# A change to a kernel

A Trainium2 kernel in raw Bass. Each change is traced through the code before it is run; then its result is given, and at the end why.

## The inputs

From the reference program:

~~~python
D_MODEL = 1024
BATCH = 1
SEQ = 512
DEPTH = 2
GRID_W = 64
CTX_LEN = 256
N_MIXERS = 2
RMS_EPS = 1e-6
RW_HEAD = 64
RW_WIDTH = D_MODEL
RW_HEADS = RW_WIDTH // RW_HEAD
W_LORA = 64
A_LORA = 64
RW_IN_COLS = 4 * RW_WIDTH + 2 * (W_LORA + A_LORA)
RW_MIX_COLS = 3 * RW_WIDTH + 2 * (W_LORA + A_LORA)
GN_EPS = 64e-5
DA_HEADS = 8
DA_HEAD = 64
DA_VHEAD = 2 * DA_HEAD
DA_QW = DA_HEADS * 2 * DA_HEAD
DA_VW = DA_HEADS * DA_VHEAD
DA_GW = DA_VW
DA_IN_COLS = 2 * DA_QW + DA_VW + DA_GW
SUBLN_EPS = 1e-5
ROPE_THETA = 10000.0
ROPE_FREQS = DA_HEAD // 4
Q_BLOCK = 128
N_A = (DEPTH + 1) // 2
N_B = DEPTH // 2
HEAD_DIM = 64
N_HEADS_MOBA = 6
N_HEADS_DIL = 6
N_HEADS_MEM = 4
D_MOBA = N_HEADS_MOBA * HEAD_DIM
D_DIL = N_HEADS_DIL * HEAD_DIM
D_MEM = N_HEADS_MEM * HEAD_DIM
D_MIX = D_MOBA + D_DIL + D_MEM
D_IN = 4 * D_MOBA + 4 * D_DIL + 2 * D_MEM
N_MEM = 256
MOBA_BLOCK = 256
MOBA_TOPK = 3
MOBA_Q_CHUNK = 32
DIL_PATTERNS = ((128, 1), (512, 4), (2048, 16))
EPS = 1e-6
def setup_inputs(seed=0):
    out = dict(first_inputs(seed))
    for name, value in second_inputs(seed + 1).items():
        if name != "x":
            out[name + "_2"] = value
    return out
def setup_inputs(seed=0):
    import zlib
    import numpy as np
    out = dict(_drawn_inputs(seed))
    spreads = {}
    factors = {'norm_g': 6.221,
     'rw_w2': 8.0,
     'rw_a0': 7.242,
     'rw_a2': 7.408,
     'rw_gn_g': 45.395,
     'rw_gn_b': 42.481,
     'da_qn': 8.0,
     'da_kn': 8.0,
     'da_lam': 8.0,
     'da_subln': 64.0,
     'mem_2': 2.775,
     'norm_g_2': 8.0,
     'mem_norm_g_2': 25.204,
     'qk_g_2': 8.0}
    for name, (base, spread) in spreads.items():
        noise = np.random.default_rng([zlib.crc32(name.encode()), seed]).standard_normal(out[name].shape)
        drawn = base * np.exp(spread * noise) if base else spread * noise
        out[name] = jnp.asarray(drawn.astype(out[name].dtype))
    for name, factor in factors.items():
        out[name] = (out[name] * factor).astype(out[name].dtype)
    return out
~~~

## The kernel

This version passes the check below. Parts that the changes do not touch are left out, as marked.

~~~python
from collections import Counter, namedtuple
from contextlib import ExitStack
import math
import numpy as np
import concourse.bass as bass
from concourse import mybir
ALU = mybir.AluOpType
ACT = mybir.ActivationFunctionType
F32 = mybir.dt.float32
F32R = mybir.dt.float32r
AX = mybir.AxisListType
NCTX, NLAT, NT = 256, 512, 768
SBUF_BASE, SBUF_BYTES = 16512, 212832
# ... lines 14 to 18 left out
for _name, _w in (("cs", 16), ("ada_b", 48), ("norm_g", 16), ("mu", 26), ("kk", 8), ("ka", 8), ("rk", 8),
                  ("gn_g", 8), ("gn_b", 8), ("a0", 16), ("w0", 16), ("qn", 1), ("kn", 1), ("subln", 1), ("ng2", 16),
# ... lines 21 to 57 left out
        before, upto = (s < q, s <= q) if d == 0 else (s > q, s >= q)
# ... lines 59 to 89 left out
NAMES = (
# ... lines 91 to 104 left out
    "nr_sq nr_mul nr_rq nr_rk nr_sin nr_cos nr_sum tok_t tok_c "
    "sc_mm sm_max sm_neg sm_exp sm_df tr_mm tr_a tr_v pv_mm pv_c pv_sq pv_n at_y yt_hi yt_lo x1_in mem_in out"
# ... lines 107 to 138 left out
        self.psum = ctx.enter_context(nc.psum_tensor("ps", [128, 8, 512], F32))
# ... lines 140 to 175 left out
class Weights:
    def __init__(self, K, c, name, plan):
        self.K, self.plan = K, plan
# ... lines 179 to 197 left out
    def split_hi(self, e, n):
        if n < len(self.plan):
# ... lines 200 to 202 left out
            e.activation(self.hi[:, n % 2], self.raw[:, n % 3], ACT.Copy).then_inc(self.K.s.w_hi, 1)
# ... lines 204 to 208 left out
def product_pe(K, e, W, n, x, cols, banks, free, ready=None):
# ... lines 210 to 234 left out
        for n, a, b, bank in parts:
# ... lines 236 to 247 left out
class Rstd:
    def __init__(self, K, name, times, sums=True):
        self.K = K
# ... lines 251 to 262 left out
    def act(self, e, i, m, r, eps, n):
# ... lines 264 to 268 left out
        e.activation(r, r, ACT.Exp, scale=-0.5).then_inc(self.exp, 1)
# ... lines 270 to 290 left out
class Norm:
    def __init__(self, K, c, name, tag, x, W, streams, A, B, hT, n, own, banks, like=None):
        s = K.s
        self.K, self.x, self.W, self.streams, self.A, self.B, self.hT, self.n, self.own = (
            K, x, W, streams, A, B, hT, n, own)
# ... lines 296 to 336 left out
    def act_root(self, e):
        e.wait_ge(self.ss, self.ss0 + 8)
        for j in range(len(self.cols)):
# ... lines 340 to 343 left out
            e.activation(r, r, ACT.Exp, scale=-0.5).then_inc(self.rs.exp, 1)
# ... lines 345 to 356 left out
    def act_modulate(self, e):
        for k in range(9):
# ... lines 359 to 364 left out
            if k != 1:
                z = max(k - 1, 0)
                e.wait_ge(self.K.s.nx_add, self.add0 + z + 1)
                e.activation(self.hT[0][:, z, 0:self.W], self.x[:, z, :], ACT.Copy).then_inc(self.hi, 1)
    def act_tail(self, e):
        e.wait_ge(self.ss, self.ss0 + 8)
        for j in range(len(self.cols)):
# ... lines 372 to 376 left out
            e.activation(r, r, ACT.Exp, scale=-0.5).then_inc(self.rs.exp, 1)
        for k in range(9):
            if k:
# ... lines 380 to 383 left out
                e.activation(self.hT[0][:, k - 1, 0:self.W], self.place(k - 1), ACT.Copy).then_inc(self.hi, 1)
# ... lines 385 to 390 left out
    def dve_tail(self, e, before=lambda: None):
# ... lines 392 to 416 left out
        self.K, self.layer, self.ring, self.mrow = K, layer, ring, mrow
# ... lines 418 to 439 left out
        K = self.K
# ... lines 441 to 444 left out
        K, AB = self.K, self.K.AB[:, self.layer]
# ... lines 446 to 452 left out
class Early(Modulation):
# ... lines 454 to 468 left out
    def act_row(self, e, c):
# ... lines 470 to 472 left out
        e.activation(self.mrow[:, c % 2, :], self.acc(c), ACT.Copy).then_inc(self.K.s.mod_row, 1)
    def pe_turn(self, e, c):
        K = self.K
# ... lines 476 to 484 left out
class Tiled(Modulation):
# ... lines 486 to 490 left out
    def act_row(self, e, c, src):
        e.wait_ge(self.K.s.mod_mm, self.mm0 + 4 * c + 4)
        e.activation(self.mrow[:, :], src, ACT.Copy).then_inc(self.K.s.mod_row, 1)
# ... lines 494 to 499 left out
class Mix:
    def __init__(self, K, c):
        self.K, T = K, K.T
# ... lines 503 to 534 left out
        K = self.K
# ... lines 536 to 544 left out
    def act_mix(self, e, n, m, mucol, dst, gp=None, bonus=0):
        K, s, i = self.K, self.K.s, m % 2
# ... lines 547 to 549 left out
        def sink(j, a, b):
# ... lines 551 to 553 left out
            elif j == 0:
                e.wait_ge(s.pad_zero, 6)
            o = 1 if a == 0 else 2
            e.activation(pad[:, a + o:b + o], K.psum[:, (2 * n + j) % 4, 0:b - a], ACT.Copy).then_inc(s.evac_a, 1)
# ... lines 558 to 565 left out
        for (a, b), o in zip(self.cols, (0, 1)):
            e.activation(dst[:, a:b], pad[:, a + o + 1:b + o + 1], ACT.Copy,
                         scale=self.omu[:, 0, mucol:mucol + 1]).then_inc(s.mix_own, 1)
    def dve_mix(self, e, n, m, mucol, dst):
        K, s, i = self.K, self.K.s, m % 2
# ... lines 571 to 594 left out
        K, s = self.K, self.K.s
# ... lines 596 to 621 left out
    @staticmethod
# ... lines 623 to 633 left out
        K, s = self.K, self.K.s
# ... lines 635 to 643 left out
        K, s = self.K, self.K.s
# ... lines 645 to 673 left out
        K, s = self.K, self.K.s
# ... lines 675 to 682 left out
    def act_post(self, e, gp):
        K, s, S9 = self.K, self.K.s, self.s9[gp % 2]
# ... lines 685 to 691 left out
        e.activation(S9[:, 7, :], k[:, :], ACT.Copy, scale=kk).then_inc(s.kk_raw, 1)
# ... lines 693 to 700 left out
        for d in range(2):
            e.wait_ge(s.cum_v, 3 * gp + 1 + 2 * d)
            K.exp_ln(e)
            e.activation(self.inverse(d), self.before(d)[0], ACT.Exp, scale=DECAY).then_inc(s.dec_a, 1)
            e.wait_ge(s.dec_a, 4 * gp + 2 * d + 1)
            e.activation(self.er[:, d], self.er[:, d], ACT.Exp, scale=-DECAY).then_inc(s.dec_a, 1)
        yield
        for x, (a, b) in enumerate(self.HALVES):
            for d in range(2):
                e.wait_ge(s.la_mm, 4 * gp + 2 * x + d + 1)
                K.table[0] = "sig"
                e.activation(S9[:, 3 * d, a:b], K.psum[:, 4 + d, 0:b - a], ACT.Sigmoid,
                             bias=K.Q("a0", 8 * d + gp, 1)).then_inc(s.a_sig, 1)
# ... lines 714 to 723 left out
    @staticmethod
# ... lines 725 to 727 left out
        K, s, u = self.K, self.K.s, gp % 2
# ... lines 729 to 734 left out
        K, s, u = self.K, self.K.s, gp % 2
# ... lines 736 to 797 left out
        K, s = self.K, self.K.s
# ... lines 799 to 822 left out
        K, s, u = self.K, self.K.s, gp % 2
# ... lines 824 to 827 left out
        K, s = self.K, self.K.s
# ... lines 829 to 853 left out
    def act_last(self, e):
        K, s, S9 = self.K, self.K.s, self.s9[1]
# ... lines 856 to 861 left out
        e.activation(S9[:, 7, :], k[:, :], ACT.Copy, scale=kk).then_inc(s.kk_raw, 1)
# ... lines 863 to 869 left out
        for d in range(2):
            e.wait_ge(s.cum_v, 22 + 2 * d)
            K.exp_ln(e)
            e.activation(self.inverse(d), self.before(d)[0], ACT.Exp, scale=DECAY).then_inc(s.dec_a, 1)
            e.wait_ge(s.dec_a, 29 + 2 * d)
            e.activation(self.er[:, d], self.er[:, d], ACT.Exp, scale=-DECAY).then_inc(s.dec_a, 1)
            yield
        for x, (a, b) in enumerate(self.HALVES):
            for d in range(2):
                e.wait_ge(s.la_mm, 28 + 2 * x + d + 1)
                K.table[0] = "sig"
                e.activation(S9[:, 3 * d, a:b], K.psum[:, 4 + d, 0:b - a], ACT.Sigmoid,
                             bias=K.Q("a0", 8 * d + 7, 1)).then_inc(s.a_sig, 1)
# ... lines 883 to 890 left out
        K, s, S9, k = self.K, self.K.s, self.s9[1], self.kb[1]
# ... lines 892 to 955 left out
        K, s = self.K, self.K.s
# ... lines 957 to 978 left out
        K = self.K
# ... lines 980 to 990 left out
        K, s = self.K, self.K.s
# ... lines 992 to 1006 left out
        K, s = self.K, self.K.s
# ... lines 1008 to 1033 left out
        K, s = self.K, self.K.s
# ... lines 1035 to 1053 left out
    def pool(self, e, fill):
# ... lines 1055 to 1060 left out
        for i in range(2):
            for cc in (0, 257, 770):
                e.memset(self.pads[i][:, cc:cc + 1], 0.0).then_inc(s.pad_zero, 1)
# ... lines 1064 to 1079 left out
class Scan:
    def __init__(self, K, c, mix):
        self.K = K
# ... lines 1083 to 1100 left out
        self.S = K.sb(c, "S", [2, 4, 64])
# ... lines 1102 to 1114 left out
        self.use, self.pp_use, self.ro_use, self.turn_use = [], {}, {}, {}
        n = Counter()
        for u in range(24):
            if self.turn(u) is not None:
                self.turn_use[u] = len(self.use)
                self.use.append((s.mod_out, self.mod.out0 + self.turn(u) + 1))
            self.pp_use[u] = len(self.use)
            for sem in (s.pp_a, s.pp_a, s.pp_v, s.pp_v):
                n[sem] += 1
                self.use.append((sem, n[sem]))
            for gp in self.read_with(u):
                self.ro_use[gp] = len(self.use)
                n[s.pp_v] += 1
                self.use.append((s.pp_v, n[s.pp_v]))
                self.use.append((s.ra_m, self.rs.done(2 * gp + 1)))
        self.iv = [(s.iv_mm0, s.iv_a0, s.iv_v0), (s.iv_mm1, s.iv_a1, s.iv_v1)]
    @staticmethod
    def turn(u):
        return u // 2 - 2 if u in range(4, 15, 2) else None
    @staticmethod
    def chunks(u):
        return range(2 * u - 4, 2 * u - 2) if 2 <= u < 14 else ()
    @staticmethod
# ... lines 1138 to 1140 left out
    @staticmethod
# ... lines 1142 to 1154 left out
        K, s, w, g, i = self.K, self.K.s, u % 2, u // 6, 6 - 2 * (u % 4)
# ... lines 1156 to 1175 left out
    def free(self, e, i):
        if i:
            e.wait_ge(*self.use[i - 1])
    def pe_prepare(self, e, u):
        K, s, ps, w = self.K, self.K.s, self.K.psum, u % 3
# ... lines 1181 to 1225 left out
    @staticmethod
    def both(d):
        return slice(d, d + 2)
    def act_prepare(self, e, u):
        s, ps, w, i = self.K.s, self.K.psum, u % 3, self.pp_use[u]
        both = ps[:, 0:2, :].rearrange("x k n -> x (k n)")
        if u >= 3:
            e.wait_ge(*self.iv_at(u - 3, mm=16))
        elif u == 2:
            e.wait_ge(s.st_sp, 96)
        e.wait_ge(s.pp_mm, i + 1)
        e.activation(self.BK[w][:, 2:4].rearrange("x n t -> x (n t)"), both, ACT.Copy).then_inc(s.pp_a, 1)
        yield
        e.wait_ge(s.pp_mm, i + 2)
        e.activation(self.vax[w][:].rearrange("x k q j t -> x (k q j t)"), both, ACT.Copy).then_inc(s.pp_a, 1)
# ... lines 1241 to 1250 left out
        s, ps, w, i = self.K.s, self.K.psum, u % 3, self.pp_use[u]
# ... lines 1252 to 1310 left out
    def pe_level(self, e, u, l, b):
        K, ps = self.K, self.K.psum
# ... lines 1313 to 1317 left out
        for d, q in QUADS:
            for c, h in TILES:
# ... lines 1320 to 1322 left out
                elif b == "p":
# ... lines 1324 to 1330 left out
        ps = self.K.psum
# ... lines 1332 to 1346 left out
    def pe_invert(self, e, u):
        K, s, ps, w = self.K, self.K.s, self.K.psum, u % 3
        x, mm = 2 + 2 * (u % 2), self.iv[u % 2][0]
        e.wait_ge(*self.use[self.pp_use[u] + 2])
# ... lines 1351 to 1379 left out
        e.wait_ge(*self.use[self.pp_use[u] + 1])
        e.wait_ge(*self.use[self.pp_use[u] + 3])
# ... lines 1382 to 1409 left out
        for d, c in QUADS:
            for p, j in TILES:
                e.matmul(ps[half(j), 6 + p, self.place(u, d, c)], self.vax[w][half(p), 0, 2 * d + c, j, :],
                         self.V[half(p), c, 0, blk64(2 * d + j)], start=(d, c) == (0, 0), stop=False,
                         skip_group_check=True)
            for p, j in TILES:
                m = e.matmul(ps[half(j), 6 + p, blk64(4 + 2 * d + c)], self.V[half(p), c, 1, blk64(2 * d + j)],
                             self.vax[w][half(p), 0, 2 * d + c, j, :], start=False, stop=False, skip_group_check=True)
        m.then_inc(mm, 1)
        yield
    def act_invert(self, e, u):
        s, ps = self.K.s, self.K.psum
# ... lines 1422 to 1427 left out
        e.activation(self.D1.rearrange("x q j t -> x (q j t)"), ps[:, x, :], ACT.Copy).then_inc(a, 1)
# ... lines 1429 to 1432 left out
        elif u == 1:
            e.wait_ge(s.st_sp, 96)
        for l in range(1, 5):
            e.wait_ge(*self.iv_at(u, mm=2 * l + 2))
            e.activation(self.DE[u % 2][:, 1 - l % 2, :, 0:256], banks[:, :, 0:256], ACT.Copy).then_inc(a, 1)
            yield
            e.wait_ge(*self.iv_at(u, mm=2 * l + 3))
            e.activation(self.DE[u % 2][:, 1 - l % 2, :, 256:512], banks[:, :, 256:512], ACT.Copy).then_inc(a, 1)
# ... lines 1441 to 1447 left out
        e.activation(self.E6[:, :, :], banks[:, :, 0:256], ACT.Copy).then_inc(a, 1)
# ... lines 1449 to 1452 left out
        e.activation(self.Z[:, :, :], banks, ACT.Copy).then_inc(a, 1)
# ... lines 1454 to 1457 left out
    def dve_invert(self, e, u):
        s, ps, w = self.K.s, self.K.psum, u % 3
# ... lines 1460 to 1471 left out
        for l in range(1, 6):
# ... lines 1473 to 1478 left out
            elif l == 1:
# ... lines 1480 to 1508 left out
    def pe_chain(self, e, u):
        s, ps = self.K.s, self.K.psum
        S = self.S
        e.wait_ge(*self.iv_at(u, mm=16))
        e.wait_ge(*self.iv_at(u, v=8))
        for h in range(2):
# ... lines 1515 to 1520 left out
            for d, p in QUADS:
                c = h if d == 0 else 1 - h
                for j in range(2):
                    e.matmul(ps[half(j), 6 + p, blk64(4 + 2 * d + c)], self.QG[half(j), u % 2, c, 1, 2 * p + d, :],
                             S[half(j), sc, 2 * p + d, :], start=False, stop=False, skip_group_check=True)
            for d, p in QUADS:
                c = h if d == 0 else 1 - h
                for j in range(2):
                    m = e.matmul(ps[half(j), 6 + p, self.place(u, d, c)], S[half(j), sc, 2 * p + d, :],
                                 self.QG[half(j), u % 2, c, 0, 2 * p + d, :], start=False, stop=h == 1,
                                 skip_group_check=True)
# ... lines 1532 to 1534 left out
        s, ps, S = self.K.s, self.K.psum, self.S
# ... lines 1536 to 1550 left out
    def dve_output(self, e, u):
# ... lines 1552 to 1555 left out
        if self.first(u, 0):
            if u == 0:
                e.wait_ge(self.mix.st_out[1], 384)
            if u >= 12 and u % 6 == 0:
                e.wait_ge(*self.use[self.ro_use[2 * (u // 6 - 2) + 1]])
# ... lines 1561 to 1570 left out
        K, s = self.K, self.K.s
# ... lines 1572 to 1588 left out
    def act_readout(self, e, gp):
        K, s = self.K, self.K.s
# ... lines 1591 to 1594 left out
        e.wait_ge(*self.use[i])
# ... lines 1596 to 1601 left out
        for j, (a, b) in enumerate(self.cols):
# ... lines 1603 to 1606 left out
            e.activation(rr[:, a:b], rr[:, a:b], ACT.Exp, scale=-0.5).then_inc(self.rs.exp, 1)
        yield
    def dve_readout(self, e, gp):
        K, s = self.K, self.K.s
# ... lines 1611 to 1627 left out
        K, s = self.K, self.K.s
# ... lines 1629 to 1689 left out
        K, s = self.K, self.K.s
# ... lines 1691 to 1721 left out
class Mid:
    def __init__(self, K, c, W, scan):
        self.K, self.W, self.scan, self.mod = K, W, scan, scan.mod
# ... lines 1725 to 1744 left out
        K, s, scan = self.K, self.K.s, self.scan
# ... lines 1746 to 1761 left out
    def pool(self, e):
        K, s = self.K, self.K.s
# ... lines 1764 to 1767 left out
        for k in range(6):
# ... lines 1769 to 1771 left out
            elif k == 3:
# ... lines 1773 to 1792 left out
    def act(self, e):
        K, s, rs = self.K, self.K.s, self.scan.rs
# ... lines 1795 to 1798 left out
        def high(a, b):
            for k in range(a, b):
                e.wait_ge(y_in[k % 4], 16 * (k // 4 + 1))
                e.activation(self.yT[0][:, k, :], self.yr[k % 4][:, :], ACT.Copy).then_inc(s.y_hi, 1)
        high(0, 4)
        for gp, (o, sq, rr, src, bg), bank in self.pairs():
# ... lines 1805 to 1809 left out
        for gp, (o, sq, rr, src, bg), bank in self.pairs():
            for j, (a, b) in enumerate(self.cols):
# ... lines 1812 to 1816 left out
                e.activation(rr[:, a:b], rr[:, a:b], ACT.Exp, scale=-0.5).then_inc(rs.exp, 1)
        for gp, (o, sq, rr, src, bg), bank in self.pairs():
            e.wait_ge(s.ro_v, 3 * gp - 15)
            e.activation(self.yT[0][:, gp, :], o, ACT.Copy).then_inc(s.y_hi, 1)
# ... lines 1821 to 1829 left out
        K, s, rs = self.K, self.K.s, self.scan.rs
        for gp, (o, sq, rr, src, bg), bank in self.pairs():
# ... lines 1832 to 1838 left out
        for gp, (o, sq, rr, src, bg), bank in self.pairs():
            for j, (a, b) in enumerate(self.cols):
                rs.dve_first(e, 2 * gp + j, K.psum[:, bank + j, 0:b - a], sq[:, a:b], rr[:, a:b], 64e-5, 64.0)
        for gp, (o, sq, rr, src, bg), bank in self.pairs():
# ... lines 1843 to 1865 left out
    @staticmethod
    def bank(k, j):
        return 2 + 2 * (k % 3) + j
    def pe_part(self, e, k, q0, q1):
        K, s, W = self.K, self.K.s, self.W
        (hi, lo), wh, wl = self.yT, W.hi[:, k % 2], W.lo[:, k % 2]
        e.wait_ge(s.w_lo, W.lo0 + k + 1)
        for j, (a, b) in enumerate(self.cols):
# ... lines 1874 to 1876 left out
            for q in range(q0, q1):
                if k == 0 and j == 0 and q < 6:
                    e.wait_ge(s.y_lo, q + 1)
                elif k == 0 and j == 0:
# ... lines 1881 to 1887 left out
        K, s = self.K, self.K.s
        e.wait_ge(s.ch_o, 24)
        for gp, (o, sq, rr, src, bg), bank in self.pairs():
# ... lines 1891 to 1895 left out
        for gp, (o, sq, rr, src, bg), bank in self.pairs():
# ... lines 1897 to 1910 left out
class Diff:
    def __init__(self, K, c, W, hT, x2, norm):
        self.K, self.W, self.hT, self.x2, self.norm = K, W, hT, x2, norm
# ... lines 1914 to 1922 left out
        self.st = [K.sb(c, f"st{i}", [8]) for i in range(3)]
        self.aT = two("aT", [6, 512])
# ... lines 1925 to 1927 left out
        self.c0 = {w: K.count(w, n) for w, n in (
            ("nr_sq", 24), ("nr_mul", 8), ("nr_rq", 512), ("nr_rk", 512), ("nr_sin", 16), ("nr_cos", 16), ("nr_sum", 16),
            ("tok_t", 16), ("tok_c", 16), ("sc_mm", 64), ("sm_max", 64), ("sm_neg", 64), ("sm_exp", 64),
            ("sm_df", 128), ("tr_mm", 64), ("tr_a", 32), ("tr_v", 32), ("pv_mm", 8), ("pv_c", 8), ("pv_sq", 8),
            ("pv_n", 8), ("at_y", 8), ("yt_hi", 8), ("yt_lo", 8))}
        self.use = []
        s = K.s
        for h in range(8):
            E = lambda i: (s.evac_a, self.ea0 + 6 * h + i)
            M = lambda i: (s.ra_m, self.ra.done(3 * h + i))
            t = lambda i: (s.tok_c, 2 * h + i)
            self.use += [E(1), E(2), M(0), E(3), E(4), M(1), M(2), E(5), E(6), t(1), t(2)]
        self.cols = {512: [(256, 768)], NT: spans(NT)}
    def take(self, e, i):
        if i >= 3:
            e.wait_ge(*self.use[i - 3])
# ... lines 1944 to 1949 left out
        K, s, psum = self.K, self.K.s, self.K.psum
# ... lines 1951 to 1962 left out
        bank = self.take(e, i + 2)
        for qt in range(4):
# ... lines 1965 to 1993 left out
    def act_project(self, e, h):
        K, s, psum = self.K, self.K.s, self.K.psum
        n, i, b = 8 + 4 * h, 11 * h, h % 2
        ev = self.ea0 + 6 * h
        def evac(out, bank, block, j):
            e.wait_ge(s.prod, self.W.prod(block, j))
            e.activation(out, psum[:, bank, 0:out.shape[-1]], ACT.Copy).then_inc(s.evac_a, 1)
        def square_evac(out, sq, bank, block, j, col):
# ... lines 2002 to 2004 left out
            e.activation(out, m, ACT.Copy, scale=col).then_inc(s.evac_a, 1)
# ... lines 2006 to 2008 left out
        if h >= 2:
            e.wait_ge(s.sc_mm, 8 * (h - 1))
# ... lines 2011 to 2021 left out
        if h >= 2:
            e.wait_ge(s.sm_exp, 8 * (h - 1))
# ... lines 2024 to 2039 left out
        if h >= 2:
            e.wait_ge(s.at_y, h - 1)
        e.wait_ge(s.prod, self.W.prod(n + 3, 0))
        K.table[0] = "silu"
# ... lines 2044 to 2053 left out
    def dve_project(self, e, h):
        K, s, psum = self.K, self.K.s, self.K.psum
# ... lines 2056 to 2083 left out
            self.ra.dve_rest(e, 3 * h + 1 + j, self.sq[1][:, a:c], self.R[1][:, a:c], 64.0)
        yield
        yield
        turned(k[:, 256:768], 1)
        scaled(k, self.R[1], 1, 2)
        yield
        if h >= 2:
            e.wait_ge(s.pv_mm, h - 1)
        for j, (a, c) in enumerate(((0, 4), (4, 6))):
            e.wait_ge(s.tok_t, 2 * h + j + 1)
            e.tensor_copy(self.vb[b][:, a:c, :], psum[:, (i + 9 + j) % 3, 0:128 * (c - a)].rearrange(
                "p (n c) -> p n c", c=128)).then_inc(s.tok_c, 1)
        yield
    def pool_project(self, e, h):
        s, b, n = self.K.s, h % 2, 8 + 4 * h
        q, k, cos = self.qb[b], self.kb[b], self.ac[:, 0:512]
        def turned(buf, z):
            e.wait_ge(*self.exchanged(h, z))
            e.tensor_tensor(buf, buf, cos, ALU.mult).then_inc(s.nr_cos, 1)
        if h:
            self.W.split_lo(e, n + 1)
        yield
        yield
        self.W.split_lo(e, n + 2)
        yield
        yield
        yield
        turned(q[:, :], 0)
        self.W.split_lo(e, n + 3)
        yield
        yield
        yield
        turned(k[:, 256:768], 1)
# ... lines 2117 to 2135 stand in the diff
                e.wait_ge(s.sm_df, 4 * z + 4)
                if qt == 0 and h:
                    e.wait_ge(s.rb_m, self.rb.done(h - 1))
                elif qt:
                    e.wait_ge(s.tr_v, z)
            else:
                e.wait_ge(s.tr_a, z + 1)
            for n in range(n0, n1):
                m = e.transpose(psum[:, 3, 128 * (n - n0):128 * (n - n0) + 128],
                                self.p[0][z % 3][:, 128 * n:128 * n + 128], K.ident)
            m.then_inc(s.tr_mm, 1)
        e.wait_ge(s.nr_mul, h + 1)
        scores(0)
        yield
        if h:
            self.pe_end(e, h - 1)
        scores(1)
        yield
        for qt in range(4):
            if qt:
                turn(qt - 1, 4, 6)
            if qt < 2:
# ... lines 2158 to 2166 stand in the diff
        for n in range(6):
            m = e.matmul(psum[:, 3, :], v[:, n, :], self.aT[b][:, n, :], start=n == 0, stop=n == 5)
        m.then_inc(s.pv_mm, 1)
        yield
    def pe_end(self, e, h):
        K, s = self.K, self.K.s
        e.wait_ge(s.pv_sq, h + 1)
        self.rb.pe(e, h, K.psum[:, 3, :], K.ones, self.sq[2][:, :])
    def act_attend(self, e, h):
        K, s, psum, b = self.K, self.K.s, self.K.psum, h % 2
        def scores(qt):
            z = 4 * h + qt
            st = self.st[z % 3]
            for cc in range(2):
                K.exp_ln(e)
# ... lines 2182 to 2189 stand in the diff
        if h:
            self.act_end(e, h - 1)
        scores(1)
        yield
        for qt in range(4):
            if qt < 2:
                scores(qt + 2)
            yield
            if qt == 0 and h >= 2:
                e.wait_ge(s.pv_mm, h - 1)
            e.wait_ge(s.tr_mm, 2 * (4 * h + qt) + 1)
            e.activation(self.aT[b][:, 0:4, 128 * qt:128 * qt + 128],
                         psum[:, 3, :].rearrange("p (n c) -> p n c", c=128), ACT.Copy).then_inc(s.tr_a, 1)
# ... lines 2203 to 2209 stand in the diff
        e.activation(self.sq[2][:, :], self.x2[:, h, :], ACT.Square).then_inc(s.pv_sq, 1)
        yield
    def act_end(self, e, h):
        self.rb.act(e, h, self.K.psum[:, 3, :], self.R[2][:, :], 1e-5, 128.0)
    def dve_attend(self, e, h):
        K, s, psum, b = self.K, self.K.s, self.K.psum, h % 2
        def scores(qt):
            z = 4 * h + qt
# ... lines 2218 to 2226 stand in the diff
                                ALU.mult, ALU.mult).then_inc(s.sm_neg, 1)
        def differ(qt):
            z = 4 * h + qt
            st, p0, p1 = self.st[z % 3], self.p[0][z % 3], self.p[1][z % 3]
            e.wait_ge(s.sm_exp, 2 * z + 2)
            e.reciprocal(st[:, 4:6], st[:, 2:4]).then_inc(s.sm_df, 1)
            e.wait_ge(s.sm_df, 4 * z + 1)
            e.tensor_scalar(st[:, 5:6], st[:, 5:6], K.sm[:, 67:68], None, ALU.mult).then_inc(s.sm_df, 1)
            e.wait_ge(s.sm_df, 4 * z + 2)
            e.tensor_scalar(p1[:, :], p1[:, :], st[:, 5:6], None, ALU.mult).then_inc(s.sm_df, 1)
            e.wait_ge(s.sm_df, 4 * z + 3)
            e.scalar_tensor_tensor(out=p0[:, :], in0=p0[:, :], scalar=st[:, 4:5], in1=p1[:, :], op0=ALU.mult,
                                   op1=ALU.add).then_inc(s.sm_df, 1)
        def turn(qt):
            z = 4 * h + qt
            e.wait_ge(s.tr_mm, 2 * z + 2)
            e.tensor_copy(self.aT[b][:, 4:6, 128 * qt:128 * qt + 128],
                          psum[:, 3, 0:256].rearrange("p (n c) -> p n c", c=128)).then_inc(s.tr_v, 1)
        scores(0)
        yield
        if h:
            self.dve_sums(e, h - 1)
        scores(1)
        yield
        for qt in range(4):
            if qt == 1 and h >= 2:
                e.wait_ge(s.pv_mm, h - 1)
            differ(qt)
            if qt:
                turn(qt - 1)
            if qt == 0 and h:
                self.dve_end(e, h - 1)
# ... lines 2259 to 2266 left out
    def dve_end(self, e, h):
        K, s = self.K, self.K.s
        self.rb.dve_rest(e, h, self.sq[2][:, :], self.R[2][:, :], 128.0)
        e.wait_ge(s.rb_r, self.rb.done(h))
        e.scalar_tensor_tensor(out=self.x2[:, h, :], in0=self.x2[:, h, :], scalar=K.sm[:, 68:69],
# ... lines 2272 to 2279 left out
    def pool_end(self, e, h):
# ... lines 2281 to 2283 left out
        e.tensor_tensor(self.x2[:, h, :], self.x2[:, h, :], self.gb[h % 2][:, :], ALU.mult).then_inc(s.at_y, 1)
    def act_split(self, e, h):
        s = self.K.s
        e.wait_ge(s.prod, self.W.used(39))
        e.wait_ge(s.at_y, h + 1)
        e.activation(self.hT[0][:, h, 0:512], self.x2[:, h, :], ACT.Copy).then_inc(s.yt_hi, 1)
    def pool_split(self, e, h):
        s = self.K.s
        e.wait_ge(s.yt_hi, h + 1)
        e.tensor_tensor(self.hT[1][:, h, 0:512], self.x2[:, h, :], self.hT[0][:, h, 0:512].bitcast(F32),
# ... lines 2294 to 2306 left out
        K, s = self.K, self.K.s
# ... lines 2308 to 2315 left out
        K, s = self.K, self.K.s
        self.together(lambda h: self.pe_project(e, h), lambda h: self.pe_attend(e, h), lambda h: self.pe_end(e, h),
                      lambda h: None)
    def act(self, e):
        K, s = self.K, self.K.s
        e.wait_ge(s.lam_v, 4)
        K.exp_ln(e)
        e.activation(K.sm[:, 64:66], K.sm[:, 64:66], ACT.Exp).then_inc(s.lam_e, 1)
        self.together(lambda h: self.act_project(e, h), lambda h: self.act_attend(e, h), lambda h: self.act_end(e, h),
                      lambda h: self.act_split(e, h))
    def dve(self, e):
        K, s = self.K, self.K.s
        sm, lv = K.sm, K.Q("lam")
        for i in range(2):
# ... lines 2330 to 2334 left out
            e.reduce_sum(sm[:, 64 + i:65 + i], sm[:, 0:64], AX.X).then_inc(s.lam_v, 1)
# ... lines 2336 to 2350 left out
class Second:
    def __init__(self, K, c, W, x2, diff):
        self.K, self.W, self.x2, self.diff = K, W, x2, diff
# ... lines 2354 to 2358 left out
        with ExitStack() as cl:
            self.mem = [K.sb(cl, "mem0", [8, 256], at=diff.end), K.sb(cl, "mem1", [8, 256])]
            for l in range(2):
                A = lambda k, s, l=l: K.Q("ng2", 8 * l + k, 1)
                Am = lambda k, s, l=l: K.Q("mng2", 8 * l + k, 1)
                self.nx.append(Norm(K, cl, "nx", "n", x2, 512, [(0, 512, 0)], A, None, self.hT, 3, False, (6,),
# ... lines 2365 to 2368 left out
        self.aT = [K.sb(c, f"aTc{i}", [4, 512]) for i in range(3)]
# ... lines 2370 to 2376 left out
        self.st = [K.sb(c, f"stc{i}", [8]) for i in range(4)]
# ... lines 2378 to 2380 left out
        self.c0 = {w: K.count(w, n) for w, n in (
            ("nr_sq", 32), ("nr_mul", self.scaled(16)), ("nr_rq", 768), ("nr_rk", 768), ("nr_sin", 24), ("nr_cos", 24), ("nr_sum", 24),
            ("tok_t", 16), ("tok_c", 16), ("sc_mm", 128), ("sm_max", 128), ("sm_neg", 128), ("sm_exp", 128),
            ("sm_df", 256), ("tr_mm", 128), ("tr_a", 64), ("tr_v", 64), ("pv_mm", 16), ("at_y", 16), ("yt_hi", 16),
            ("yt_lo", 16))}
        self.use, self.use0 = [], []
        s = K.s
        for P in range(16):
            self.use0.append(len(self.use))
            E = lambda i: (s.evac_a, self.ea0 + 4 * P + i)
            M = lambda i: (s.ra_m, self.ra.done(2 * P + i))
            self.use += [E(1), E(2), M(0), E(3), M(1), E(4), (s.tok_c, self.c0["tok_c"] + P + 1)]
    @staticmethod
    def kind(P):
        return min(P % 8 // 3, 2)
    @staticmethod
    def turned(P):
        return 12 * (P // 8) + 2 * min(P % 8, 6)
    @staticmethod
# ... lines 2400 to 2403 left out
    def take(self, e, i):
        if i >= 3:
            e.wait_ge(*self.use[i - 3])
# ... lines 2407 to 2409 left out
    def wide(self, P):
        return 512 if self.kind(P) < 2 else 256
    def pe_project(self, e, P):
        K, s, psum, o = self.K, self.K.s, self.K.psum, self.c0
        n, i, b, w, t = self.block(P), self.use0[P], P % 2, self.wide(P), self.kind(P) < 2
# ... lines 2415 to 2428 left out
        bank = self.take(e, i + 2)
        if self.kind(P) == 1:
# ... lines 2431 to 2451 left out
        bank = self.take(e, i + 6)
# ... lines 2453 to 2457 left out
    def roots(self, P):
        if self.kind(P) == 1:
            return self.sq[0][:, :], self.R[0][:, :], 512
        return self.mq[:, :], self.rq[P % 2][:, :], 8
    def act_project(self, e, P):
        K, s, psum, o = self.K, self.K.s, self.K.psum, self.c0
        n, i, b, w, t = self.block(P), self.use0[P], P % 2, self.wide(P), self.kind(P) < 2
        def evac(out, use, z):
            e.wait_ge(s.prod, self.W.prod(n + z, 0))
            e.activation(out, psum[:, use % 3, 0:out.shape[-1]], ACT.Copy).then_inc(s.evac_a, 1)
        def square_evac(out, sq, use, z):
            if P and (z or self.kind(P - 1) == 1):
                e.wait_ge(s.nr_mul, o["nr_mul"] + (self.scaled(P) if z else self.scaled(P - 1) + 1))
            elif P:
                e.wait_ge(self.ra.ss, self.ra.ss0 + 2 * P - 1)
            e.wait_ge(s.prod, self.W.prod(n + z, 0))
            m = psum[:, use % 3, 0:out.shape[-1]]
            e.activation(sq, m, ACT.Square).then_inc(s.nr_sq, 1)
            g = 6 * (P // 8) + 2 * self.kind(P) + z
            e.activation(out, m, ACT.Copy, scale=K.sm[:, 72 + g:73 + g] if z and self.kind(P) != 1 else
# ... lines 2478 to 2481 left out
        if P >= 2:
            e.wait_ge(s.sc_mm, o["sc_mm"] + 8 * (P - 1))
            e.wait_ge(s.at_y, o["at_y"] + P - 1)
# ... lines 2485 to 2488 left out
        if P >= 2:
            e.wait_ge(s.sm_exp, o["sm_exp"] + 8 * (P - 1))
# ... lines 2491 to 2504 left out
        K.table[0] = "silu"
# ... lines 2506 to 2516 left out
    def dve_project(self, e, P):
        K, s, psum, o = self.K, self.K.s, self.K.psum, self.c0
        i, b, w, t = self.use0[P], P % 2, self.wide(P), self.kind(P) < 2
        q, k, sin = self.qb[b], self.kb[b], self.bc[:, 512:1024]
        def rstd(z, use):
# ... lines 2522 to 2524 left out
            self.ra.dve_first(e, 2 * P + z, psum[:, use % 3, 0:wr], M, r, 1e-6, 64.0)
# ... lines 2526 to 2529 left out
        def scaled(buf, z):
# ... lines 2531 to 2535 left out
            if z == 0 and self.kind(P) != 1:
# ... lines 2537 to 2556 left out
        if P >= 2:
            e.wait_ge(s.pv_mm, o["pv_mm"] + P - 1)
        e.wait_ge(s.tok_t, o["tok_t"] + P + 1)
        e.tensor_copy(self.vb[b][:, 0:w // 128, :], psum[:, (i + 6) % 3, 0:w].rearrange(
            "p (n c) -> p n c", c=128)).then_inc(s.tok_c, 1)
        yield
    def pool_project(self, e, P):
        s, o, b, w, t, n = self.K.s, self.c0, P % 2, self.wide(P), self.kind(P) < 2, self.block(P)
        q, k, cos = self.qb[b], self.kb[b], self.bc[:, 0:512]
        def turned(buf, z):
            e.wait_ge(*self.exchanged(P, z))
            e.tensor_tensor(buf, buf, cos, ALU.mult).then_inc(s.nr_cos, 1)
        if P % 8:
            self.W.split_lo(e, n + 1)
        yield
        yield
        self.W.split_lo(e, n + 2)
        yield
        yield
        self.W.split_lo(e, n + 3)
        yield
        if t:
            turned(q[:, :], 0)
        yield
        self.W.split_lo(e, n + 4)
        yield
        if t:
            turned(k[:, :], 1)
        yield
    def steps(self, scores, scale, finish):
        scores(0)
        yield
        for z in range(8):
            scale(z)
            if z % 2 == 0 and z < 6:
                scores(z + 2)
            if z:
                finish(z - 1)
            yield
        finish(7)
# ... lines 2597 to 2612 stand in the diff
            e.wait_ge(s.sm_df, o["sm_df"] + 2 * i + 2)
            if i >= 2:
                e.wait_ge(s.tr_a if i % 2 else s.tr_v, o["tr_a" if i % 2 else "tr_v"] + i // 2)
            for y in range(n // 128):
# ... lines 2617 to 2623 stand in the diff
            if P:
                e.wait_ge(s.at_y, o["at_y"] + P)
            nk = 4 if t else 2
            for y in range(nk):
                q0 = 128 * y if t else 0
                for j in range(2):
                    m = e.matmul(psum[64 * j:64 * j + 64, 6, q0:512], v[:, y, 64 * j:64 * j + 64],
                                 self.aT[(2 * P + j) % 3][:, y, q0:512], start=y == 0, stop=y == nk - 1,
                                 skip_group_check=True)
            m.then_inc(s.pv_mm, 1)
        e.wait_ge(s.nr_mul, o["nr_mul"] + self.scaled(P + 1))
        yield from self.steps(scores, lambda z: None, finish)
        values()
    def act_attend(self, e, P):
        K, s, psum, o, b = self.K, self.K.s, self.K.psum, self.c0, P % 2
        def exponent(z):
            i, n = 8 * P + z, self.keys(P, z)
            st, pp = self.st[i % 4], self.pr[i % 4]
            K.exp_ln(e)
# ... lines 2643 to 2649 stand in the diff
            if j:
                e.wait_ge(s.tr_mm, o["tr_mm"] + i + 1)
                if P:
                    e.wait_ge(s.pv_mm, o["pv_mm"] + P)
                e.activation(self.aT[(2 * P + j) % 3][:, 0:n // 128, 128 * qt:128 * qt + 128],
                             psum[:, 7, 0:n].rearrange("p (n c) -> p n c", c=128), ACT.Copy).then_inc(s.tr_a, 1)
        yield from self.steps(lambda z: (exponent(z), exponent(z + 1)), lambda z: None, finish)
        e.wait_ge(s.at_y, o["at_y"] + P + 1)
        if P >= 8:
            e.wait_ge(s.prod, self.W.used(87))
        e.activation(self.yT[0][:, P % 8, :], self.yo[:, :], ACT.Copy).then_inc(s.yt_hi, 1)
    def dve_attend(self, e, P):
        K, s, psum, o = self.K, self.K.s, self.K.psum, self.c0
        kind = self.kind(P)
        def maximum(z):
            i, qt, n = 8 * P + z, z // 2, self.keys(P, z)
            st, pp = self.st[i % 4], self.pr[i % 4]
            if i >= 4:
                e.wait_ge(s.tr_mm, o["tr_mm"] + i - 3)
            e.wait_ge(s.sc_mm, o["sc_mm"] + i + 1)
            if kind < 2:
                w0 = (1024 if kind == 0 else 1536) + 384 - 128 * qt
                e.tensor_tensor_reduce(out=pp[:, 0:n], in0=psum[:, 4 + i % 2, 0:n], in1=self.bc[:, w0:w0 + n],
# ... lines 2673 to 2679 stand in the diff
            else:
                e.wait_ge(s.ra_r, self.ra.done(2 * P))
                e.tensor_scalar(st[:, 1:2], st[:, 0:1], self.rq[P % 2][:, z:z + 1], -1.0, ALU.mult,
                                ALU.mult).then_inc(s.sm_neg, 1)
        def scale(z):
            i, n = 8 * P + z, self.keys(P, z)
            st, pp = self.st[i % 4], self.pr[i % 4]
            e.wait_ge(s.sm_exp, o["sm_exp"] + i + 1)
            e.reciprocal(st[:, 3:4], st[:, 2:3]).then_inc(s.sm_df, 1)
            e.wait_ge(s.sm_df, o["sm_df"] + 2 * i + 1)
            e.tensor_scalar(pp[:, 0:n], pp[:, 0:n], st[:, 3:4], None, ALU.mult).then_inc(s.sm_df, 1)
        def finish(z):
            i, (qt, j), n = 8 * P + z, divmod(z, 2), self.keys(P, z)
            if j == 0:
                e.wait_ge(s.tr_mm, o["tr_mm"] + i + 1)
                if P >= 2:
                    e.wait_ge(s.pv_mm, o["pv_mm"] + P - 1)
                e.tensor_copy(self.aT[(2 * P + j) % 3][:, 0:n // 128, 128 * qt:128 * qt + 128],
                              psum[:, 3, 0:n].rearrange("p (n c) -> p n c", c=128)).then_inc(s.tr_v, 1)
        yield from self.steps(lambda z: (maximum(z), maximum(z + 1)), scale, finish)
        e.wait_ge(s.pv_mm, o["pv_mm"] + P + 1)
        e.wait_ge(s.evac_a, self.ea0 + 4 * P + 4)
        if P:
            e.wait_ge(s.yt_lo, o["yt_lo"] + P)
        e.tensor_tensor(self.yo[:, :], psum[:, 6, :], self.gb[P % 2][:, :], ALU.mult).then_inc(s.at_y, 1)
    def pool_attend(self, e, P):
        s, o = self.K.s, self.c0
        for _ in range(10):
            yield
        e.wait_ge(s.yt_hi, o["yt_hi"] + P + 1)
        e.tensor_tensor(self.yT[1][:, P % 8, :], self.yo[:, :], self.yT[0][:, P % 8, :].bitcast(F32),
                        ALU.subtract).then_inc(s.yt_lo, 1)
    def together(self, l, project, attend):
        run(project(8 * l))
        for P in range(8 * l, 8 * l + 7):
# ... lines 2715 to 2720 left out
    def pe_out(self, e, l):
        K, s = self.K, self.K.s
        y, lo0, ev = self.from_y(l)
        e.wait_ge(s.tok_c, self.c0["tok_c"] + 8 * l + 8)
# ... lines 2725 to 2757 left out
    def dve_out(self, e, l):
        K, s = self.K, self.K.s
# ... lines 2760 to 2765 left out
        for k in range(8):
            e.wait_ge(s.prod, self.W.prod(80 + 40 * l + k, 0))
            if l < 0:
                e.scalar_tensor_tensor(out=self.x2[:, k, :], in0=K.psum[:, k % 2, :], scalar=K.modc[:, 1, 16 + k, 0:1],
                                       in1=self.x2[:, k, :], op0=ALU.mult, op1=ALU.add).then_inc(s.evac_v, 1)
            else:
                e.tensor_tensor(self.x2[:, k, :], K.psum[:, k % 2, :], self.x2[:, k, :],
# ... lines 2773 to 2789 left out
    def sp(self, e):
        K, s = self.K, self.K.s
        e.wait_ge(s.yt_lo, self.diff.c0["yt_lo"] + 8)
        e.dma_start(self.x2[:, :, :], K.T["x1"][:, :, 256:768]).then_inc(s.x1_in, 16)
# ... lines 2794 to 2802 left out
        for k in range(8):
            e.wait_ge(s.evac_v, self.ev0 + 9 + k)
            e.dma_start(K.T["out"][:, k, :], self.x2[:, k, :]).then_inc(s.out, 16)
# ... lines 2806 to 2833 left out
def build(nc, T):
    with ExitStack() as ctx:
        K = Place(nc, ctx, T)
# ... lines 2837 to 2844 left out
        for l in range(2):
            for pi in range(8):
                kind = min(pi // 3, 2)
                if kind < 2:
                    plan += [(T["w_in2"][l, 12 * kind + pi - 3 * kind + 3 * z], 1) for z in range(4)]
# ... lines 2850 to 2855 left out
        x2 = K.sb(ctx, "x2", [8, 512], at=SBUF_BYTES - 16384)
# ... lines 2857 to 2860 left out
        with ExitStack() as c:
            diff = Diff(K, c, W, hT, x2, mid.norm)
            assert K.top <= low - 2 * 24576
        second = Second(K, ctx, W, x2, diff)
# ... lines 2865 to 2910 left out
def kernel(**inputs):
# ... lines 2912 to 2915 left out
    I = {k: _np.asarray(v) for k, v in inputs.items()}
# ... lines 2917 to 2940 left out
    put("a0", _np.concatenate([cols(I["rw_a0"][0, d]) for d in range(2)], axis=1))
# ... lines 2942 to 2968 left out
    for k, a in arrays.items():
        a = _np.ascontiguousarray(a)
        feed["in_" + k] = a
        T[k] = nc.dram_tensor("in_" + k, a.shape, _mybir.dt.float32, kind="ExternalInput").ap()
    for k, shape in (("str", (8, 6, 128, 9, 128)), ("bg", (8, 128, 2, 768)),
                     ("y", (128, 8, 768))):
        T[k] = nc.dram_tensor("s_" + k + "_dram", shape, _mybir.dt.float32, kind="Internal").ap()
    T["x1"] = nc.dram_tensor("x1s", (128, 8, 768), _mybir.dt.float32, kind="Internal").ap()
    T["out"] = nc.dram_tensor("out_x", (128, 8, 512), _mybir.dt.float32, kind="ExternalOutput").ap()
# ... lines 2978 to 2981 left out
~~~

## The check

Each version is built for the chip and then run in the instruction-level simulator with its race detector on. The run must end, and the outputs must be finite and agree with the reference within bounds. A version can fail by a data race, a semaphore race, a deadlock, NaN or inf, wrong values, a read of memory that it has not written, or a refusal by the build. The simulator fills memory that was never written with NaN and refuses most reads of bytes that still belong to an earlier tile.

## Change 1, to the kernel above

~~~diff
--- before.py
+++ after.py
@@ -2117,19 +2117,40 @@
         self.W.split_lo(e, n + 4)
         yield
         yield
+    @staticmethod
+    def score_banks(h, qt, cc):
+        return (4, 6, 0)[(2 * qt + cc) % 3 if h == 7 else cc]
+    def scored(self, h, qt, cc):
+        a = self.score_banks(h, qt, cc)
+        return self.K.psum[:, a:a + 2, :].rearrange("p a n -> p (a n)")[:, 0:768]
     def pe_attend(self, e, h):
         K, s, psum, b = self.K, self.K.s, self.K.psum, h % 2
         q, k, v = self.qb[b], self.kb[b], self.vb[b]
         def scores(qt):
             z = 4 * h + qt
             for cc in range(2):
-                if z:
+                if h == 7 and 2 * qt + cc == 2:
+                    for use in self.use[-3:]:
+                        e.wait_ge(*use)
+                elif h == 7 and 2 * qt + cc > 2:
+                    e.wait_ge(s.sm_exp, 2 * z + cc - 2)
+                elif z:
                     e.wait_ge(s.sm_exp, 2 * z - 1 + cc)
+                out = self.scored(h, qt, cc)
                 for a0, a1 in ((0, 512), (512, 768)):
-                    m = e.matmul(psum[:, 4 + 2 * cc + a0 // 512, 0:a1 - a0],
-                                 q[64 * cc:64 * cc + 64, 128 * qt:128 * qt + 128], k[64 * cc:64 * cc + 64, a0:a1],
-                                 start=True, stop=True)
+                    m = e.matmul(out[:, a0:a1], q[64 * cc:64 * cc + 64, 128 * qt:128 * qt + 128],
+                                 k[64 * cc:64 * cc + 64, a0:a1], start=True, stop=True)
                 m.then_inc(s.sc_mm, 1)
+        def values(qt):
+            z = 4 * h + qt
+            e.wait_ge(s.tr_a, z + 1)
+            e.wait_ge(s.tr_v, z + 1)
+            e.wait_ge(s.tok_c, 2 * h + 2)
+            out = psum[:, 2, 128 * qt:128 * qt + 128]
+            for n in range(6):
+                m = e.matmul(out, v[:, n, :], self.aT[b][:, n, 128 * qt:128 * qt + 128], start=n == 0, stop=n == 5)
+            if qt == 3:
+                m.then_inc(s.pv_mm, 1)
         def turn(qt, n0, n1):
             z = 4 * h + qt
             if n0 == 0:
@@ -2158,9 +2179,15 @@
                 scores(qt + 2)
             yield
             turn(qt, 0, 4)
+            if h == 7 and qt:
+                values(qt - 1)
             yield
         turn(3, 4, 6)
         yield
+        if h == 7:
+            values(3)
+            yield
+            return
         e.wait_ge(s.tr_a, 4 * h + 4)
         e.wait_ge(s.tr_v, 4 * h + 4)
         e.wait_ge(s.tok_c, 2 * h + 2)
@@ -2182,8 +2209,7 @@
                 if z >= 3:
                     e.wait_ge(s.tr_mm, 2 * (z - 2))
                 e.wait_ge(s.sm_neg, 2 * z + cc + 1)
-                e.activation(self.p[cc][z % 3][:, :],
-                             psum[:, 4 + 2 * cc:6 + 2 * cc, :].rearrange("p a n -> p (a n)")[:, 0:768], ACT.Exp,
+                e.activation(self.p[cc][z % 3][:, :], self.scored(h, qt, cc), ACT.Exp,
                              scale=self.rq[b][:, 2 * qt + cc:2 * qt + cc + 1], bias=st[:, cc:cc + 1], accum_out=st[:, 2 + cc:3 + cc]).then_inc(s.sm_exp, 1)
         scores(0)
         yield
@@ -2203,7 +2229,7 @@
             yield
         yield
         e.wait_ge(s.pv_mm, h + 1)
-        e.activation(self.x2[:, h, :], psum[:, 3, :], ACT.Copy).then_inc(s.pv_c, 1)
+        e.activation(self.x2[:, h, :], psum[:, 2 if h == 7 else 3, :], ACT.Copy).then_inc(s.pv_c, 1)
         e.wait_ge(s.pv_c, h + 1)
         if h:
             e.wait_ge(s.pv_n, h)
@@ -2218,9 +2244,7 @@
             st = self.st[z % 3]
             for cc in range(2):
                 e.wait_ge(s.sc_mm, 2 * z + cc + 1)
-                e.reduce_max(st[:, cc:cc + 1],
-                             psum[:, 4 + 2 * cc:6 + 2 * cc, :].rearrange("p a n -> p (a n)")[:, 0:768],
-                             AX.X).then_inc(s.sm_max, 1)
+                e.reduce_max(st[:, cc:cc + 1], self.scored(h, qt, cc), AX.X).then_inc(s.sm_max, 1)
                 e.wait_ge(s.sm_max, 2 * z + cc + 1)
                 e.wait_ge(s.ra_r, self.ra.done(3 * h))
                 e.tensor_scalar(st[:, cc:cc + 1], st[:, cc:cc + 1], self.rq[b][:, 2 * qt + cc:2 * qt + cc + 1], -1.0,
@@ -2597,16 +2621,24 @@
         yield
     def keys(self, P, z):
         return 128 * (z // 2 + 1) if self.kind(P) < 2 else 256
+    @staticmethod
+    def score_bank(P, z):
+        return (0 if P % 8 == 7 and z // 2 % 2 else 4) + z % 2
     def pe_attend(self, e, P):
         K, s, psum, o, b = self.K, self.K.s, self.K.psum, self.c0, P % 2
         q, k, v, t = self.qb[b], self.kb[b], self.vb[b], self.kind(P) < 2
         def scores(z):
             i, qt, n = 8 * P + z, z // 2, self.keys(P, z)
-            if i:
+            if P % 8 == 7 and z == 2:
+                for use in self.use[self.use0[P] + 4:self.use0[P] + 7]:
+                    e.wait_ge(*use)
+            elif P % 8 == 7 and z:
+                e.wait_ge(s.sm_exp, o["sm_exp"] + i - 2)
+            elif i:
                 taken = s.sm_max if self.kind((i - 1) // 8) < 2 else s.sm_exp
                 e.wait_ge(taken, o["sm_exp"] + i)
             for j in range(2):
-                e.matmul(psum[:, 4 + j, 0:n], q[64 * j:64 * j + 64, 128 * qt:128 * qt + 128],
+                e.matmul(psum[:, self.score_bank(P, z + j), 0:n], q[64 * j:64 * j + 64, 128 * qt:128 * qt + 128],
                          k[64 * j:64 * j + 64, 0:n], start=True, stop=True).then_inc(s.sc_mm, 1)
         def finish(z):
             i, n = 8 * P + z, self.keys(P, z)
@@ -2617,7 +2649,25 @@
                 m = e.transpose(psum[:, 7 if i % 2 else 3, 128 * y:128 * y + 128],
                                 self.pr[i % 4][:, 128 * y:128 * y + 128], K.ident)
             m.then_inc(s.tr_mm, 1)
+            if P % 8 == 7 and z % 2 and z > 1:
+                last_values(z // 2 - 1)
+        def last_values(qt):
+            e.wait_ge(s.tr_a, o["tr_a"] + 4 * P + qt + 1)
+            e.wait_ge(s.tr_v, o["tr_v"] + 4 * P + qt + 1)
+            if qt == 0:
+                e.wait_ge(s.tok_c, o["tok_c"] + P + 1)
+                e.wait_ge(s.at_y, o["at_y"] + P)
+            for y in range(2):
+                for j in range(2):
+                    m = e.matmul(psum[64 * j:64 * j + 64, 6, 128 * qt:128 * qt + 128], v[:, y, 64 * j:64 * j + 64],
+                                 self.aT[(2 * P + j) % 3][:, y, 128 * qt:128 * qt + 128], start=y == 0, stop=y == 1,
+                                 skip_group_check=True)
+            if qt == 3:
+                m.then_inc(s.pv_mm, 1)
         def values():
+            if P % 8 == 7:
+                last_values(3)
+                return
             e.wait_ge(s.tr_a, o["tr_a"] + 4 * P + 4)
             e.wait_ge(s.tr_v, o["tr_v"] + 4 * P + 4)
             e.wait_ge(s.tok_c, o["tok_c"] + P + 1)
@@ -2643,7 +2693,7 @@
             e.wait_ge(s.sm_neg, o["sm_neg"] + i + 1)
             if i >= 4:
                 e.wait_ge(s.tr_mm, o["tr_mm"] + i - 3)
-            e.activation(pp[:, 0:n], pp[:, 0:n] if self.kind(P) < 2 else psum[:, 4 + i % 2, 0:n], ACT.Exp,
+            e.activation(pp[:, 0:n], pp[:, 0:n] if self.kind(P) < 2 else psum[:, self.score_bank(P, z), 0:n], ACT.Exp,
                          scale=0.125 if self.kind(P) == 1 else self.rq[b][:, z:z + 1], bias=st[:, 1:2], accum_out=st[:, 2:3]).then_inc(s.sm_exp, 1)
         def finish(z):
             i, (qt, j), n = 8 * P + z, divmod(z, 2), self.keys(P, z)
@@ -2673,7 +2723,7 @@
                                        scale=1.0, scalar=-3.0e38, op0=ALU.add, op1=ALU.max,
                                        accum_out=st[:, 0:1]).then_inc(s.sm_max, 1)
             else:
-                e.reduce_max(st[:, 0:1], psum[:, 4 + i % 2, 0:n], AX.X).then_inc(s.sm_max, 1)
+                e.reduce_max(st[:, 0:1], psum[:, self.score_bank(P, z), 0:n], AX.X).then_inc(s.sm_max, 1)
             e.wait_ge(s.sm_max, o["sm_max"] + i + 1)
             if kind == 1:
                 e.tensor_scalar(st[:, 1:2], st[:, 0:1], -0.125, None, ALU.mult).then_inc(s.sm_neg, 1)
~~~

### Trace

1. The hunks in order.
- Diff: `score_banks`/`scored`; head 7 rotates score pairs over banks 4-5, 6-7, 0-1; new PE waits on `self.use[-3:]` and `sm_exp`; new `values(qt)` into bank 2.
- Diff PE loop: `values(qt - 1)` after `turn(qt, 0, 4)`; `values(3)` and early return for h = 7.
- Diff ACT exp and DVE `reduce_max` read `scored`; the ACT copy into `x2` reads bank 2 for h = 7.
- Second: `score_bank`, banks 0/1 for z = 2, 3, 6, 7 when P % 8 == 7; new PE waits.
- Second: `last_values(qt)` into bank 6 per 128 columns, called from `finish` and `values`.
- Second ACT exp and DVE `reduce_max` read `score_bank(P, z)`.

2. Diff, h = 7, index t = 2·qt + cc, z = 28 + qt. First banks: t0→4, t1→6, t2→0, t3→4, t4→6, t5→0, t6→4, t7→6. Exp number t brings `sm_exp` to 57 + t.
- t0, t1: old waits 55 and 56, head 6's last exps on banks 4 and 6.
- t3: 2·29 + 1 − 2 = 57, exp t0, same bank.
- t5: 59, exp t2, bank 0.
- t7: 61, exp t4, bank 6.
Each exp waits on `sm_neg`, which follows `reduce_max` through `sm_max`, so the DVE read is covered as well.

3. Are banks 0-1 free at t2? Uses 77..87 belong to head 7, bank = use % 3. `self.use[-3:]` are uses 85, 86, 87: E(6) on bank 1, `tok_c` 15 on bank 2, `tok_c` 16 on bank 0. The copy reads `(i + 9 + j) % 3` = 2 and 0, which agrees. Earlier uses were released through `take`. The call order in `together` is left out; `act_end`/`pe_end` handle the tail and no head 8 exists to project.

4. Operands: `out[:, 0:512]` is bank a, `out[:, 512:768]` is the first 256 columns of bank a+1. Each matmul stays in one bank. All three engines use `scored`, so addresses match.

5. Diff `values(qt)`: `tr_a` ≥ z+1 and `tr_v` ≥ z+1 cover `aT[b][:, 0:4]` and `[:, 4:6]` for that qt. `values(0)` is issued after `turn(0, 4, 6)` and `turn(1, 0, 4)`; the latter already waits `tr_v` 29, so no cycle. `tok_c` 16 frees bank 2 and delivers `v`. The groups run one after another on disjoint columns; a later `start=True` clears bits, not data, as the Trainium skill, "PSUM — Partial Sum Buffer", states. `pv_mm` rises once, to 8, on the last matmul; matmuls complete in program order per "TensorE: Matmul & The Clock Gate". ACT reads bank 2 after `pv_mm` 8. `pe_end(7)` writes bank 3 after `pv_sq` 8, which follows `pv_mm` 8 and hence `tr_v` 32. Closed.

6. Second, P = 7, kind min(7//3, 2) = 2, n = 256, i = 56 + z. `steps` calls scores(0), then scores(2), (4), (6) at z = 0, 2, 4. Banks: z 0,1→4,5; 2,3→0,1; 4,5→4,5; 6,7→0,1. Exp z brings `sm_exp` to o + 57 + z.
- scores(0): old branch, `taken` = `sm_max` (kind of P = 6 is 6//3 = 2, so in fact `sm_exp`), value o + 56. All earlier exps are done.
- scores(4): o + 58, exps 0 and 1, banks 4, 5.
- scores(6): o + 60, exps 2 and 3, banks 0, 1.
For P = 15 the numbers shift by 64. These waits are exact.

7. scores(2) waits `use[use0+4 : use0+7]`. P = 7: use0 = 49, uses 53, 54, 55 on banks 2, 0, 1: M(1), E(4), `tok_c`. The copy reads `(i + 6) % 3` = 1, matching. P = 15: use0 = 105, uses 109, 110, 111 on banks 1, 2, 0. Both banks are released in both cases. The order of PE takes inside `pe_project` is left out.

8. Row tiles: in scores the two matmuls use rows 0-63 and 64-127 and go to different banks, `score_bank(P, z + j)` differing in `z % 2`. No shared bank.

9. Do later users of banks 0/1 wait for the new readers? `pe_out` prints only `e.wait_ge(s.tok_c, ...)`, and `dve_out` reads `K.psum[:, k % 2, :]`. On the PE queue `pe_out` is issued after `finish(7)`, which waits `sm_df` ≥ 2i + 2. That follows `sm_exp` i + 1, the last exp on bank 1. In Diff, `turn(3, 0, 4)` waits `sm_df` 4z + 4, after exp 2z + 2. A PE wait holds back all later PE work, so the hazard is closed.

10. `last_values(qt)` is called in `finish(3)`, `(5)`, `(7)` for qt = 0, 1, 2, and in `values` for qt = 3. `tr_v` counts even z, `tr_a` odd z, four each per P, so 4P + qt + 1 names z = 2qt and 2qt + 1. Both transposes are issued earlier. Is there a cycle? DVE `finish(0)` waits `pv_mm` P − 1, ACT `finish(1)` waits `pv_mm` P; both come from earlier P. ACT order: exps 0-3, finish(0), exps 4, 5, finish(1). Exp 4 needs scores(4), which PE issues before `finish(1)`. ACT finish(3) comes after exps 6, 7, and PE issues scores(6) before `finish(3)`; `last_values(1)` in `finish(5)` needs that copy and gets it. `at_y` ≥ P at qt = 0 frees bank 6 from DVE's read. No deadlock.

11. Accumulation in bank 6: order is (y0, j0) start, (y0, j1) start, (y1, j0), (y1, j1). j0 writes partitions 0-63, j1 64-127, different quadrants, so neither start clears the other's bits. The next qt clears bits only after both groups finished; data of earlier columns stays. `aT` slots for P = 7 are 14 % 3 = 2 and 15 % 3 = 0, y in 0..1 matches n // 128 = 2. PE reads columns of qt while ACT and DVE write other columns. Slot reuse by later work sits behind `pv_mm`, still one increment per P. DVE reads bank 6 after `pv_mm` P + 1.

12. PE now runs a pair of scores ahead. `st[i % 4]`, `pr[i % 4]` are guarded on DVE and ACT by `tr_mm` i − 3, unchanged. In Diff, ACT has `tr_mm` 2(z − 2); DVE `scores` writes `st[z % 3]` with no such wait. For qt = 2 slot 0 differs from qt 0, 1; at h = 7, z = 30 shares slot 0 with z = 27. Its last ACT reader is exp 56; t4's matmul waits `sm_exp` 58. For qt = 3, slot 1 is shared with z = 28: exps 57, 58; t6 waits 60. For qt = 1 (z = 29, slot 2, z = 26): t2 follows t1's wait 56. Closed by those waits.

13. Weighing. No step reached a failure. Every semaphore keeps its increment count, and each moved bank has a release wait. The riskiest new access is the score write into banks 0-1, closed by `for use in self.use[-3:]` in Diff and the `use0[P] + 4:use0[P] + 7` waits in Second. The remaining doubt lies in omitted scheduling lines. The forecast is a pass.

Verdict before the run: it passes the check (chance of passing: 77 in 100).

### Result

The version passed the check. It also gave the right result on a Trainium2 chip.

## Why change 1 passed

A near version failed with a data race:

~~~text
PsumBankConflict: PSUM bank conflict (core 0): DVE READ(ps) and the earlier PE WRITE(ps) both use PSUM bank 1, partitions 0-31, and nothing orders them: the earlier instruction is PE instruction #12797 and engine DVE is only synchronized with PE instructions through #12795.
Prior Instruction I-25177 :  PE Matmult wait:S[sc_mm]>=59 out=[dt.float32@ps_set+768:[[4096, 128], [1, 256]]] in=[dt.float32@kb1_139_set+49152:[[768, 64], [1, 256]], dt.float32@qb1_137_set+32896:[[512, 64], [1, 128]]] start_tensor_calc=True stop_tensor_calc=True tile_size=(64, 128) tile_position=(64, 0)  update:S[sc_mm]++1
[cut]
~~~

From that version to this one (the hunks that bear on the fault; 3 others are left out):

~~~diff
--- before.py
+++ after.py
@@ -2118,11 +2118,10 @@
         yield
         yield
+    @staticmethod
+    def score_banks(h, qt, cc):
+        return (4, 6, 0)[(2 * qt + cc) % 3 if h == 7 else cc]
     def scored(self, h, qt, cc):
-        if self.spare(h, qt):
-            return self.K.psum[:, 0:3, :].rearrange("p a n -> p (a n)")[:, 768 * cc:768 * cc + 768]
-        return self.K.psum[:, 4 + 2 * cc:6 + 2 * cc, :].rearrange("p a n -> p (a n)")[:, 0:768]
-    @staticmethod
-    def spare(h, qt):
-        return h == 7 and qt % 2 == 1
+        a = self.score_banks(h, qt, cc)
+        return self.K.psum[:, a:a + 2, :].rearrange("p a n -> p (a n)")[:, 0:768]
     def pe_attend(self, e, h):
         K, s, psum, b = self.K, self.K.s, self.K.psum, h % 2
@@ -2130,16 +2129,14 @@
         def scores(qt):
             z = 4 * h + qt
-            if self.spare(h, qt) and qt == 1:
-                for use in self.use[-3:]:
-                    e.wait_ge(*use)
             for cc in range(2):
-                if h == 7 and qt >= 2:
-                    e.wait_ge(s.sm_exp, 2 * z - 3 + cc)
-                elif z and not self.spare(h, qt):
+                if h == 7 and 2 * qt + cc == 2:
+                    for use in self.use[-3:]:
+                        e.wait_ge(*use)
+                elif h == 7 and 2 * qt + cc > 2:
+                    e.wait_ge(s.sm_exp, 2 * z + cc - 2)
+                elif z:
                     e.wait_ge(s.sm_exp, 2 * z - 1 + cc)
                 out = self.scored(h, qt, cc)
-                for a0, a1 in ((256, 768), (0, 256)) if self.spare(h, qt) and cc else ((0, 512), (512, 768)):
-                    if self.spare(h, qt) and cc and a0 == 0:
-                        e.wait_ge(s.sc_mm, 2 * z + 1)
+                for a0, a1 in ((0, 512), (512, 768)):
                     m = e.matmul(out[:, a0:a1], q[64 * cc:64 * cc + 64, 128 * qt:128 * qt + 128],
                                  k[64 * cc:64 * cc + 64, a0:a1], start=True, stop=True)
~~~

The rule comes from the Trainium skill, "PSUM — Partial Sum Buffer", and the message agrees: two engines may not touch one bank × quadrant unordered, even at disjoint columns.

The near version packed both score sets of an odd `qt` into `psum[:, 0:3, :]` at `768 * cc`. Bank 1 held columns 0-255 for cc = 0 and 256-511 for cc = 1. The message's matmul writes 256 columns at `ps_set+768` and waits `sc_mm>=59`, which is 2z + 1 for z = 29: h = 7, qt = 1, cc = 1. The message is cut before the DVE instruction, but it has DVE synchronized through #12795, two PE instructions before the write at #12797. In the printed order that is the last matmul of cc = 0, which raises `sc_mm` to 59, so the read is `reduce_max` of cc = 0, which waits `2 * z + cc + 1` = 59 too. Both start on the same count, and nothing orders them: DVE does not wait for the write's own increment, 60, and PE does not wait for the read.

`(4, 6, 0)[(2 * qt + cc) % 3 if h == 7 else cc]` gives each set a whole bank pair. A pair returns three sets later, behind `e.wait_ge(s.sm_exp, 2 * z + cc - 2)`: for t = 2·qt + cc = 3..7 the waits are 57..61, exactly the exp of set t − 3, which follows its `reduce_max` through `sm_neg`. The first write into banks 0-1 waits on `self.use[-3:]`, which frees banks 1, 2 and 0.

The trace in hindsight. Step 2 decided it: its bank table gives each score set its own pair, and the waits 55, 56, 57, 59, 61 recount correctly. Step 13 named the score write into banks 0-1 as the riskiest access and closed it by the release waits; the near version had the `self.use[-3:]` wait and failed on another ground, two sets sharing bank 1. The trace never asked about that sharing, though steps 2 and 4 exclude it. Steps 3, 7 and 9 rested on left-out lines: the call order in `together`, the takes in `pe_project`, and the body of `pe_out`. The simulator pass and the chip run settle those doubts for this version.

To carry over. When a change moves matmul outputs to other PSUM addresses so that PE can run ahead, map each output to its banks, not its columns. Check that no bank is written for the next set while DVE or ACT, released by the previous set's semaphore count, may still read it.
